# A change to a kernel

A Trainium2 kernel in raw Bass. Each change is traced through the code before it is run; then its result is given, and at the end why.

## The inputs

From the reference program:

~~~python
D_MODEL = 1024
BATCH = 1
SEQ = 512
DEPTH = 2
CTX_LEN = 256
GRID_W = 64
N_EVEN = (DEPTH + 1) // 2
N_ODD = DEPTH // 2
EPS = 1e-6
D_FOURIER = D_MODEL // 2
N_FOURIER_GROUPS = 4
FOURIER_GROUP_DIM = D_FOURIER // N_FOURIER_GROUPS
D_HYENA = D_MODEL // 2
HYENA_EMB_DIM = 33
HYENA_BANDS = (HYENA_EMB_DIM - 1) // 2
HYENA_FILTER_WIDTH = 64
HYENA_TARGET = 1e-2
HYENA_FAST_DECAY_PCT = 0.3
HYENA_SLOW_DECAY_PCT = 1.5
HYENA_MIN_DECAY = math.log(HYENA_TARGET) / HYENA_FAST_DECAY_PCT
HYENA_MAX_DECAY = math.log(HYENA_TARGET) / HYENA_SLOW_DECAY_PCT
MLA_HEADS = 16
Q_LORA_RANK = 256
KV_LORA_RANK = 128
QK_NOPE_DIM = 64
QK_ROPE_DIM = 32
V_HEAD_DIM = 64
QK_HEAD_DIM = QK_NOPE_DIM + QK_ROPE_DIM
ROPE_THETA = 10000.0
Q_BLOCK = 128
D_FF = 2816
N_MEM = 256
DA_HEADS = 4
DA_HEAD_DIM = 64
DA_V_DIM = 2 * DA_HEAD_DIM
DA_WIDTH = DA_HEADS * DA_V_DIM
HG_HEADS = 4
HG_DK = 128
HG_DV = 128
HG_WIDTH = HG_HEADS * HG_DV
HG_CHUNK = 64
HG_MIN_FORGET = 1e-20
MX_HEADS = 4
CONV_W = 3
def setup_inputs(seed=0):
    out = dict(first_inputs(seed))
    for name, value in second_inputs(seed + 1).items():
        if name != "x":
            out[name + "_2"] = value
    return out
def setup_inputs(seed=0):
    import zlib
    import numpy as np
    out = dict(_drawn_inputs(seed))
    spreads = {}
    factors = {'ctx': 3.252,
     'norm1': 7.996,
     'norm2': 33.733,
     'b_mod': 3.244,
     'ffn_conv_b': 64.0,
     'hy_conv_b': 8.0,
     'hy_filt_b1': 8.0,
     'hy_filt_b2': 8.0,
     'hy_filt_b3': 8.0,
     'hy_freq': 8.0,
     'mla_q_a_norm': 63.108,
     'mla_kv_a_norm': 64.0,
     'mla_q_norm': 58.258,
     'mla_k_norm': 64.0,
     'da_lambda_2': 3.129,
     'da_norm_g_2': 33.149,
     'hg_lb_fwd_2': 8.0,
     'hg_lb_bwd_2': 8.0,
     'hg_norm_g_2': 29.293,
     'conv_b_2': 6.651,
     'mem_2': 4.727,
     'w_mem_kv_2': 4.661}
    for name, (base, spread) in spreads.items():
        noise = np.random.default_rng([zlib.crc32(name.encode()), seed]).standard_normal(out[name].shape)
        drawn = base * np.exp(spread * noise) if base else spread * noise
        out[name] = __import__('jax').numpy.asarray(drawn.astype(out[name].dtype))
    for name, factor in factors.items():
        out[name] = (out[name] * factor).astype(out[name].dtype)
    return out
~~~

## The kernel

This version passes the check below. Parts that the changes do not touch are left out, as marked.

~~~python
import math
from contextlib import ExitStack
from functools import partial
from itertools import chain, count
import numpy as np
import concourse.bass as bass
from concourse import mybir
ALU = mybir.AluOpType
ACT = mybir.ActivationFunctionType
AX = mybir.AxisListType.X
F32 = mybir.dt.float32
F32R = mybir.dt.float32r
# ... lines 13 to 15 left out
S = 512
SC = 256
DFF = 2816
FT = DFF // 128
EPS = 1e-6
# ... lines 21 to 31 stand in the diff
               ("ffn_conv_b", 44), ("hy_conv_w", 36), ("hy_conv_b", 12), ("hy_bias", 4),
               ("mla_q_a_norm", 2), ("mla_kv_a_norm", 1), ("ln_in_g_2", 8), ("ln_in_b_2", 8),
               ("hg_lb_fwd_2", 8), ("hg_lb_bwd_2", 8), ("ln1_g_2", 16), ("ln1_b_2", 16),
               ("conv_w_2", 264), ("conv_b_2", 88), ("ln2_g_2", 16), ("ln2_b_2", 16),
               ("filt", 4)]:
    PCOLS[_n] = _at
    _at += _w
NP = _at
ROWS = {"mla_q_norm": 0, "mla_k_norm": 96, "da_norm_g_2": 192, "hg_norm_g_2": 448, "da_lambda_2": 704}
NROW = 1216
class Steps:
# ... lines 43 to 45 left out
    def up(self, *key):
        self.n += 1
        if key:
            assert Steps.counted or key not in self.value, key
            self.value[key] = self.n
        return self.sem, 1
    def at(self, *key):
        if not Steps.counted:
            return self.sem, self.value.get(key, 0)
        return self.sem, self.value[key]
    def now(self):
        return self.sem, self.n
# ... lines 58 to 68 left out
class Banks:
# ... lines 70 to 73 left out
        self.turn, self.holder, self.kept = list(range(8)), [None] * 8, set()
        self.place, self.former, self.pools = {}, {}, {}
    def claim(self, pool, n):
        self.pools[pool] = [x for x in self.turn if x not in self.kept][:n]
        self.kept.update(self.pools[pool])
    def take_in(self, pool, *key):
        b = self.pools[pool].pop(0)
        self.pools[pool].append(b)
        self.former[key], self.holder[b], self.place[key] = self.holder[b], key, b
        return b
    def release(self, pool):
        for b in self.pools.pop(pool):
            self.kept.discard(b)
            self.turn.remove(b)
            self.turn.append(b)
    def take(self, *key):
        b = next(x for x in self.turn if x not in self.kept)
        self.turn.remove(b)
        self.turn.append(b)
        self.former[key], self.holder[b] = self.holder[b], key
        self.place[key] = b
        return b
# ... lines 96 to 103 left out
    def emptied(self, key, steps, *name):
        up = steps.up(*name)
        self.empty[key] = (steps.sem, steps.n)
        return up
    def free(self, *key):
        before = self.former[key]
        if before is None:
            return None, 0
        return self.empty[before] if Steps.counted else (None, 0)
# ... lines 113 to 117 left out
class Engine:
    def __init__(self, e):
        self.e, self.met = e, {}
    def wait_ge(self, sem, value):
        if value > self.met.get(id(sem), 0):
            self.met[id(sem)] = value
            self.e.wait_ge(sem, value)
# ... lines 125 to 139 left out
        self.copy, self.activation, self.mul = e.copy, e.activation, e.mul
# ... lines 141 to 143 left out
        self.tensor_tensor, self.tensor_copy, self.memset = e.tensor_tensor, e.tensor_copy, e.memset
class Ring:
# ... lines 146 to 151 stand in the diff
    def raw(self, src, n, parts=128):
        if self.n == len(self.order):
            self.order.append((src, parts, n))
        self.n += 1
        return self.n - 1
# ... lines 157 to 163 stand in the diff
        self.ask(self.p + SPLITS)
        return self.p - 1
    def here(self, name):
        at = self.beside.setdefault(self.n, [])
        if name not in at:
            at.append(name)
    def ap(self, r):
        src, parts, n = self.order[r]
        return self.tile[0:parts, r % SLOTS, 0:n]
    def landed(self, r):
        return self.sems[r % SLOTS], 16 * (r // SLOTS + 1)
    def frees(self, r, steps, *name):
        up = steps.up(*name)
        self.freed[r] = (steps.sem, steps.n)
        return up
    def frees_too(self, r, steps):
        self.freed[r] = (steps.sem, steps.n)
class Parts:
    def __init__(self, high, low):
        self.high, self.low = high, low
# ... lines 184 to 187 left out
        self.key, self.units = key, units
        self.last, self.kt = units[-1][0], units[-1][2]
class Linear:
    def __init__(self, ring, name):
        self.ring, self.name, self.groups = ring, name, []
    def group(self, key, srcs):
        units = []
        for src, n, k0, k1 in srcs:
# ... lines 196 to 199 left out
    def rows(self, src, n0, n1, kt, per=8, k0=0, kind="n"):
        for n in range(n0, n1):
            self.group((kind, n) if kind != "n" else n,
                       [(src[n][:, (k0 + a) * 128:(k0 + min(a + per, kt)) * 128], (min(a + per, kt) - a) * 128,
                         a, min(a + per, kt)) for a in range(0, kt, per)])
        return self
    def crossed(self, src, n, kt, per):
        units = [[] for _ in range(n)]
# ... lines 208 to 214 left out
    for _ in gen:
        pass
def program(nc, dr, out):
    ctx = ExitStack()
    with ctx:
# ... lines 220 to 223 left out
        X = sb("X", [128, 8, S])
        CX = sb("CX", [128, 8, SC])
        ringt = sb("ring", [128, SLOTS, SLOT])
        pv = sb("pv", [128, NP])
        rows = sb("rows", [128, NROW])
# ... lines 229 to 236 left out
        T = sb("T", [128, NT, 512])
        WH = sb("WH", [128, SPLITS, SLOT], F32R)
        WL = sb("WL", [128, SPLITS, SLOT], F32R)
        base = (nc.sbuf_base + 31) // 32 * 32
        slab = sb("slab", [128, ARENA + 8])
        AR = nc.alloc_sbuf_tensor_at("AR", [128, ARENA], F32, offset=base)
# ... lines 243 to 258 stand in the diff
        def ps(*key):
            return PS[bank.place[key]]
        def col(name, i, parts=128):
            return pv[0:parts, PCOLS[name] + i:PCOLS[name] + i + 1]
# ... lines 263 to 273 left out
        def hx(k):
# ... lines 275 to 280 left out
            return [(dr[name][lead][c][q], 1024, 2 * q, 2 * q + 2) for q in range(4)]
        def ffn_plan(name, wname, dname, i, nst):
# ... lines 283 to 289 stand in the diff
                if p + 1 < len(sizes):
# ... lines 291 to 296 stand in the diff
        L_out = Linear(ring, "fh_out").rows(dr["fh_w_out"], 0, 8, 8)
        L_ffn0 = ffn_plan("ffn0", "ffn_w_up", "ffn_w_down", 0, 2)
        L_a = Linear(ring, "mla_a").rows(dr["mla_w_a"], 0, 3, 8)
        L_o = Linear(ring, "mla_o").rows(dr["mla_w_o"], 0, 8, 8)
        L_ffn1 = ffn_plan("ffn1", "ffn_w_up", "ffn_w_down", 1, 1)
        L_tok, L_mq, L_hg, L_hv, L_mix, L_ffb = [], [], [], [], [], []
        for l_ in range(2):
# ... lines 304 to 308 left out
            L_hg.append(Linear(ring, f"hg{l_}").rows(dr["w_in_feat"][l_], 0, 12, 8))
            t_ = Linear(ring, f"hv{l_}")
            for c_ in (3, 4):
# ... lines 312 to 336 stand in the diff
                ring.rest += 1
# ... lines 338 to 347 stand in the diff
            opened = []
            for g in pair:
                streams = ins(g)
# ... lines 351 to 353 left out
            for k in range(pair[0].kt):
                c = slice(k * 128, k * 128 + 128)
                for g, streams, bs, p in opened:
                    if k == 0:
                        pe.wait_ge(*low_done(p))
                    for i, (get, N, ready) in enumerate(streams):
# ... lines 360 to 362 left out
                        pe.wait_ge(*ready.high(k))
                        pe.matmul(o, WH[:, p % SPLITS, c], get(k)[0], k == 0, False)
                        pe.matmul(o, WL[:, p % SPLITS, c], get(k)[0], False, False)
                for g, streams, bs, p in opened:
                    for i, (get, N, ready) in enumerate(streams):
                        pe.wait_ge(*ready.low(k))
                        m = pe.matmul(PS[bs[i]][:, 0:N], WH[:, p % SPLITS, c], get(k)[1], False, k == g.kt - 1)
                    if k == g.kt - 1:
                        m.then_inc(*split.pe.up("used", p))
                yield
        def unit_pe(pe, L, g, unit, streams, bs, order=None):
            p, k0, k1 = unit
# ... lines 375 to 377 left out
            for k in order:
                c = slice((k - k0) * 128, (k - k0) * 128 + 128)
                high, low = WH[:, p % SPLITS, c], WL[:, p % SPLITS, c]
                first, last = k0 == 0 and k == order[0], k1 == g.kt and k == order[-1]
                for i, (get, N, ready) in enumerate(streams):
                    o = PS[bs[i]][:, 0:N]
                    xh, xl = get(k)
# ... lines 385 to 411 left out
        def linear_pe(pe, L, ins, beside=None, groups=None, front=0):
# ... lines 413 to 520 left out
        COLUMNS = {"in": [(c, j) for c in (4, 5, 6) for j in range(4)],
# ... lines 522 to 633 left out
                pool.tensor_copy(T[:, acc, 0:N], src).then_inc(*nm.g.up("add", name, k))
            else:
                pool.wait_ge(*nm.g.at("add", name, k - 1))
                pool.tensor_tensor(T[:, acc, 0:N], T[:, acc, 0:N], src, ALU.add).then_inc(*nm.g.up("add", name, k))
# ... lines 638 to 642 left out
        def whole_pe(pe, name, N, at, shared=None):
# ... lines 644 to 653 left out
            dve.tensor_scalar(T[:, r, 0:N], ps("sum", name)[:, 0:N], 1.0 / DD, eps, ALU.mult,
                              ALU.add).then_inc(*bank.emptied(("sum", name), nm.v, "ms", name))
# ... lines 656 to 681 left out
            def low(j):
                k, s = items[j]
                if in_pool(sts, k, s, inplace):
                    return
                hi, lo = sts[s].parts(k)
                dve.wait_ge(*nm.a.at("high", name, j))
                dve.scalar_tensor_tensor(lo, part_d(sts, j, k, s, inplace), sts[s].bias(k), hi, ALU.add,
                                         ALU.subtract).then_inc(*nm.v.up("low", name, j))
# ... lines 690 to 698 left out
                root = ps("whole", q.name)[:, 0:q.N] if q.r is None else T[:, q.r, 0:q.N]
# ... lines 700 to 750 left out
        def ln_sums_a(act, q, n, done):
            if n == 0:
                act.activation(spare[:, :], ones[:, 0:1], ACT.Sqrt).then_inc(*nm.a.up())
            act.wait_ge(*done)
            if n >= 2:
                act.wait_ge(*nm.g.at("add", q.name + "2", n - 2))
            act.activation(T[:, 4 + n % 2, :], X[:, n, :], ACT.Square).then_inc(*nm.a.up("square", q.name, n))
        def ln_sums_g(pool, q, n, done):
            if n < 7:
                gather_g(pool, q.name, n, 6, X[:, n, :], S, done)
                gather_g(pool, q.name + "2", n, 7, T[:, 4 + n % 2, :], S, nm.a.at("square", q.name, n))
# ... lines 762 to 786 left out
            dve.scalar_tensor_tensor(t, ps("sum", q.name)[:, 0:128], 1.0 / D, T[:, 2, 0:128], ALU.mult,
                                     ALU.subtract).then_inc(*bank.emptied(("sum", q.name), nm.v))
# ... lines 789 to 794 left out
        def mean_a(act, q):
            act.wait_ge(*nm.pe.at("first total", q.name))
            act.activation(T[:, 2, 0:128], ps("first", q.name)[:, 0:128], ACT.Square, scale=1.0 / D).then_inc(
                *bank.emptied(("first", q.name), nm.a, "square of mean", q.name))
            root_a(act, q.name, 128, 0)
            act.wait_ge(*nm.pe.at("mean", q.name))
            act.mul(T[:, 1, :], ps("mean", q.name)[:, :], 1.0 / D).then_inc(*nm.a.up("mean", q.name))
        def ln_g(pool, q):
            for k in range(OFF, 8):
                pool.wait_ge(*nm.a.at("mean", q.name))
                pool.tensor_tensor(X[:, k, :], X[:, k, :], T[:, 1, :], ALU.subtract).then_inc(*nm.g.up("off", q.name, k))
# ... lines 806 to 841 left out
        def conv_a(act, steps, name, dst, src, w1, b):
            act.activation(dst, src, ACT.Identity, scale=w1, bias=b).then_inc(*steps.up("conv", *name))
# ... lines 844 to 953 left out
        ORDER = ((0, 0), (0, 1), (1, 0))
# ... lines 955 to 1106 left out
            dve.reciprocal(sm[:, 192:200], ps("sizes")[:, 0:8]).then_inc(*bank.emptied(("sizes",), hy.v, "rn"))
# ... lines 1108 to 1342 left out
        def out_v(dve):
            for k in range(4, 8):
                for s in range(2):
                    hi, lo = halves[s](k)
                    dve.wait_ge(*trn.a.at("y", k, s))
                    dve.tensor_tensor(lo, y_of(k, s), hi, ALU.subtract).then_inc(*trn.v.up("low", k, s))
            for g in L_out.groups:
                residual_v(dve, L_out, g, g.key, 2, 0, 2)
        def out_g(pool):
            for s in (1, 0):
                for k in range(4):
                    hi, lo = halves[s](k)
                    pool.wait_ge(*trn.a.at("y", k, s))
                    pool.tensor_tensor(lo, y_of(k, s), hi, ALU.subtract).then_inc(*trn.g.up("low", k, s))
            for g in L_out.groups:
                rest_to(pool, g.last + 2)
                residual_g(pool, g.key, ["n1x", "n1c"])
            rest_to(pool, g.last + 3)
# ... lines 1361 to 1367 stand in the diff
        def gate_tile(L, n, s, val_conv):
            N = (S, SC)[s]
            return T[:, (2 * n + s) % 4 if L.nst == 2 else n % 2 if val_conv else n % 4, 0:N]
        def ffn_pe(pe, L, ready, beside=None):
            def ins(g):
                if g.key[0] == "up":
                    return [(halves[s], (S, SC)[s], ready(s)) for s in range(L.nst)]
                o = L.bounds[g.key[0]]
                return [(lambda k, s=s: hidden(L, o + k, s), (S, SC)[s],
                         lambda k, s=s: [fw.v.at("low", L.name, o + k, s)]) for s in range(L.nst)]
            linear_pe(pe, L, ins, beside, front=2)
        def ffn_a(act, L, cw, cb, val_conv, down_a, end=lambda: None, beside=iter(())):
            slots = 8 if L.nst == 2 else 12
            for x, g in enumerate(L.groups):
# ... lines 1382 to 1384 left out
                kind, nn = g.key
# ... lines 1386 to 1388 left out
                n, val = nn // 2, nn % 2
# ... lines 1390 to 1413 left out
        def ffn_v(dve, L, cw, val_conv, down_v, beside=iter(())):
# ... lines 1415 to 1433 left out
                        dve.tensor_tensor(d, d, d2, ALU.mult).then_inc(*fw.v.up("gated", L.name, n, s))
# ... lines 1435 to 1445 left out
        def ffn_g(pool, L, down_g, end=lambda: None):
# ... lines 1447 to 1452 left out
        def is_final(L, g):
            return g.key[0] == len(L.sizes) - 1
        def ffn1_v(dve, L, beside=iter(())):
            def down(dve, L, g):
                residual_v(dve, L, g, g.key[1], 5, L.i, L.nst)
            ffn_v(dve, L, lambda j, n: col("ffn_conv_w", 66 * L.i + 22 * j + n), False, down, beside)
        def ffn1_a(act, L, sums, beside=iter(())):
            def down(act, L, g):
                if is_final(L, g):
                    residual_a(act, L, g, g.key[1], sums)
# ... lines 1463 to 1465 left out
            def down(pool, L, g):
                if is_final(L, g):
                    residual_g(pool, g.key[1], sums)
            ffn_g(pool, L, down)
        def last_ffn_a(act, L, q, cw, cb, val_conv, beside=iter(())):
            def down(act, L, g):
                if is_final(L, g):
                    ln_sums_a(act, q, g.key[1], lin.v.at("res", L.name, g.key, 0))
            ffn_a(act, L, cw, cb, val_conv, down, lambda: mean_a(act, q), beside)
        def last_ffn_g(pool, L, q):
            def down(pool, L, g):
                if is_final(L, g):
                    ln_sums_g(pool, q, g.key[1], lin.v.at("res", L.name, g.key, 0))
            ffn_g(pool, L, down, lambda: ln_g(pool, q))
# ... lines 1480 to 1502 left out
            def ready(s):
                return parts_done("n2", sts, s)
# ... lines 1505 to 1902 left out
        def latent(heads, last_mod, front, turn, back, values, high, banks=lambda: None, end=lambda i: None):
# ... lines 1904 to 1984 left out
            def high(k):
                if k:
                    lat_low_v(dve, k - 1)
# ... lines 1988 to 1992 left out
            def high(k):
                if k < 6:
                    lat_high_a(act, k)
# ... lines 1996 to 2114 left out
        def ln_a(act, q, between=lambda: None, casts=0):
# ... lines 2116 to 2375 left out
        TOTS = {1: 4096, 2: 8192, 4: 4096, 8: 5632, 16: 6400, 32: 26624, 64: 26816, 128: 26912}
# ... lines 2377 to 2729 left out
        def mix_pe(pe, l):
            L, streams = L_mix[l], [(mixed, S, lambda k: [trn.v.at("mix", l, k)])]
# ... lines 2732 to 2755 left out
        def mix_g(pool, l, q):
            rest_to(pool, L_mix[l].groups[0].units[0][0] + 2)
            for g in L_mix[l].groups:
                rest_to(pool, g.last + 2)
# ... lines 2760 to 2772 stand in the diff
        ins_of = [ln_in, ln_2[0]]
        def tensor(pe):
            pe.wait_ge(*lds["ident"])
            pe.wait_ge(*st0.g.at("ones"))
# ... lines 2777 to 2801 left out
            for l in range(2):
                ready = parts_done(ins_of[l].name, [ins_of[l]], 0, True)
# ... lines 2804 to 2820 left out
                ln_pe(pe, ln_1[l], lin.v.at("res", L_mix[l].name, 7, 0))
                if l == 0:
                    mem_keys_pe(pe, 1, lambda: whole_pe(pe, ln_1[0].name, S, 0))
# ... lines 2824 to 2836 stand in the diff
            dve.wait_ge(*lds["masks"])
            dve.tensor_copy(masks[:, :], buf(20480, 640).bitcast(I32)).then_inc(*st0.v.up("masks"))
# ... lines 2839 to 2941 left out
        def gpsimd(pool):
            pool.memset(cs[:, :, :], 0.0).then_inc(*st0.g.up("zero"))
            pool.memset(ones[:, :], 1.0).then_inc(*st0.g.up("ones"))
# ... lines 2945 to 2958 left out
            for l in range(2):
# ... lines 2960 to 2962 left out
                rest_to(pool, g.last + 3)
                recur_in_g(pool, l)
# ... lines 2965 to 2971 stand in the diff
            sp.dma_start(X[:, :, :], dr["xT"]).then_inc(*lds["x"])
            sp.dma_start(CX[:, :, :], dr["ctxT"]).then_inc(*lds["cx"])
            sp.dma_start(buf(20480, 640).bitcast(I32), dr["masks"]).then_inc(*lds["masks"])
            for r in range(len(ring.order) + 1):
                for name in ring.beside.get(r, ()):
                    if name == "inputs":
                        sp.dma_start(rows[:, :], dr["rows"]).then_inc(*lds["rows"])
# ... lines 2979 to 2981 left out
                        sp.dma_start(wf[0:64, :], dr["filt_w"]).then_inc(*lds["fw"])
                        sp.dma_start(tabs, dr["rope1f"].rearrange("p (a b) -> p a b", a=4)).then_inc(*lds["rope"])
                    elif name == "cond in":
                        sp.wait_ge(*nm.a.at("high", "n0", 15))
                        sp.wait_ge(*nm.v.at("low", "n0", 14))
                        sp.wait_ge(*nm.g.at("low", "n0", 15))
# ... lines 2988 to 3047 left out
    for L in (S, SC):
# ... lines 3049 to 3062 left out
    for s_, L in enumerate((S, SC)):
# ... lines 3064 to 3111 left out
    arr["rows"] = _np.tile(_np.concatenate([a[n].reshape(-1) for n in ROWS])[None, :], (128, 1))
# ... lines 3113 to 3120 left out
    fw = _np.zeros((64, 192), _np.float32)
# ... lines 3122 to 3146 left out
    arr["w_down"] = tiled(a["w_down_2"])
    nc = _bacc.Bacc("TRN2", target_bir_lowering=False, num_devices=1, dynamic_dma_scratch_size=1024)
    arrays, dr = {}, {}
# ... lines 3150 to 3152 left out
        dr[name] = nc.dram_tensor(f"in_{name}", v.shape, _mybir.dt.from_np(v.dtype), kind="ExternalInput").ap()
# ... lines 3154 to 3158 left out
~~~

## The check

Each version is built for the chip and then run in the instruction-level simulator with its race detector on. The run must end, and the outputs must be finite and agree with the reference within bounds. A version can fail by a data race, a semaphore race, a deadlock, NaN or inf, wrong values, a read of memory that it has not written, or a refusal by the build. The simulator fills memory that was never written with NaN and refuses most reads of bytes that still belong to an earlier tile.

## Change 1, to the kernel above

~~~diff
--- before.py
+++ after.py
@@ -21,11 +21,12 @@
 LN_EPS = 1e-5
 GUESS = 1597463007.0
 ALPHA = 4.0 ** 0.25
-SLOTS = 9
+SLOTS = 8
 SPLITS = 3
 SLOT = 1024
 NT = 8
-ARENA = 27200
+ARENA = 28224
+FRONT = 2
 PCOLS = {}
 _at = 0
 for _n, _w in [("c", 8), ("c_ctx", 8), ("norm1", 16), ("norm2", 16), ("b_mod", 96), ("ffn_conv_w", 132),
@@ -146,6 +147,7 @@
     def __init__(self, tile, sems):
         self.tile, self.sems, self.splits = tile, sems, []
         self.order, self.place, self.freed, self.beside = [], {}, {}, {}
+        self.made, self.carried, self.named = {}, {}, {}
         self.start()
     def start(self):
         self.n, self.p, self.asked, self.cast, self.rest = 0, 0, 0, 0, 0
@@ -157,7 +159,10 @@
     def ask(self, upto):
         while self.asked < min(upto, len(self.splits)):
             src, n = self.splits[self.asked]
-            self.place[self.asked] = self.raw(src, n)
+            for key, tile in self.carried.get(self.asked, ()):
+                self.named[key] = self.raw(tile, SLOT)
+            if src is not None:
+                self.place[self.asked] = self.raw(src, n)
             self.asked += 1
     def next(self):
         self.p += 1
@@ -243,16 +248,19 @@
         FR = nc.alloc_sbuf_tensor_at("FR", [128, 12, 2, 512], F32R, offset=base)
         HX = nc.alloc_sbuf_tensor_at("HX", [128, 8, 2, S], F32R, offset=base + 4 * 12288)
         HC = nc.alloc_sbuf_tensor_at("HC", [128, 8, 2, SC], F32R, offset=base + 4 * 20480)
+        XF = [nc.alloc_sbuf_tensor_at(f"XF{k}", [128, 2, 4, 256], F32R, offset=base + 4 * o)
+              for k, o in enumerate((10240, 20480, 22528, 25600))]
         PS = [ctx.enter_context(nc.psum_tensor(f"ps{i}", [128, 512], F32)) for i in range(8)]
         bank = Banks()
         ring = Ring(ringt, [sem(f"ring{i}_landed") for i in range(SLOTS)])
         works = {}
         for w_ in ("split", "mod", "norm", "lin", "filt", "four", "hyena", "ffn", "mla", "att", "turn", "da", "mem",
-                   "hgrn", "start"):
+                   "hgrn", "start", "seven"):
             works[w_] = Work(sem, w_)
         split, mod, nm, lin, filt, four = (works[x] for x in ("split", "mod", "norm", "lin", "filt", "four"))
         hy, fw, mla, att, trn, da, mem, hg, st0 = (works[x] for x in ("hyena", "ffn", "mla", "att", "turn", "da", "mem",
                                                                      "hgrn", "start"))
+        sv = works["seven"]
         lds = {}
         for x in ("pv", "ident", "x", "cx", "rows", "masks", "pos", "invf", "z", "fw", "rope", "cond in", "cond late", "mem0", "mem1"):
             lds[x] = (sem(f"{x}_landed"), 16)
@@ -283,7 +291,7 @@
             sizes = [6, 6, 5, 5] if nst == 2 else [11, 11]
             L = Linear(ring, name)
             L.sizes, L.bounds, L.nst, L.i = sizes, [sum(sizes[:p]) for p in range(len(sizes) + 1)], nst, i
-            L.down_last = []
+            L.down_last, L.slots = [], 12 if nst == 1 else 8
             up, down = dr[wname][i], dr[dname][i]
             for p in range(len(sizes)):
                 L.rows(up, 2 * (L.bounds[p] + (p > 0)), 2 * L.bounds[p + 1], 8, kind="up")
@@ -291,6 +299,42 @@
                     L.rows(up, 2 * L.bounds[p + 1], 2 * L.bounds[p + 1] + 2, 8, kind="up")
                 L.rows(down, 0, 8, sizes[p], per=6, k0=L.bounds[p], kind=p)
                 L.down_last.append(L.groups[-1].last)
+            return L
+        def seven_plan(name, wname, dname, i):
+            L = Linear(ring, name)
+            L.sizes, L.nst, L.i, L.slots = [3, 4, 5, 5, 5], 1, i, 10
+            L.bounds = [sum(L.sizes[:p]) for p in range(len(L.sizes) + 1)]
+            up, down = dr[wname][i], dr[dname][i]
+            L.rows(up, 0, 2 * FRONT, 8, kind="up")
+            L.unit, L.downs, L.down_last = {}, {}, []
+            def made(kind, j, n, loads=()):
+                p = L.unit[kind, j] = len(ring.splits)
+                ring.splits.append((None, n))
+                ring.made[p] = (L, kind, j)
+                if loads:
+                    ring.carried[p] = [((L.name, x), up[x]) for j_ in loads for x in (2 * j_, 2 * j_ + 1)]
+            rows = [(x, n) for x in range(len(L.sizes)) for n in range(8)]
+            def some(at, n):
+                for _ in range(n):
+                    x, row = rows.pop(0)
+                    L.rows(down, row, row + 1, L.sizes[x], per=6, k0=L.bounds[x], kind=x)
+                    L.downs.setdefault(at, []).append(L.groups[-1])
+                    if row == 7:
+                        L.down_last.append(L.groups[-1].last)
+            after = dict(zip(range(4, 22), (2, 2, 2, 2, 2, 2, 2, 1, 1, 2, 2, 2, 1, 1, 1, 1, 1, 1)))
+            for j in range(FRONT, FT + 1):
+                if j < FT:
+                    made("11", j, 512, range(j, min(j + 2, FT)) if j == FRONT else range(j + 1, min(j + 2, FT)))
+                if j > FRONT:
+                    made("3 12", j - 1, 1024)
+                if j < FT:
+                    made("1 2", j, 1024)
+                else:
+                    some("between", 1)
+                if j > FRONT:
+                    made("4 22", j - 1, 1024)
+                some(j, after.get(j, 0))
+            some("end", len(rows))
             return L
         L_in = Linear(ring, "fh_in").rows(dr["fh_w_in"], 0, 2, 8)
         L_in.rows(dr["fh_w_in"], 4, 16, 8).rows(dr["fh_w_in"], 2, 4, 8)
@@ -312,25 +356,50 @@
                 t_.group(c_, chunk("w_in_tok", l_, c_))
             L_hv.append(t_)
             L_mix.append(Linear(ring, f"mix{l_}").crossed(dr["w_out"][l_], 2, 12, 6).rows(dr["w_out"][l_], 2, 8, 12, per=6))
-            L_ffb.append(ffn_plan(f"ffb{l_}", "w_up", "w_down", l_, 1))
+            L_ffb.append(seven_plan(f"ffb{l_}", "w_up", "w_down", l_))
         in_vector = {p + 2 for t_ in L_hv for g_ in t_.groups for p, _, _ in g_.units}
+        in_vector |= {p for p, (_, kind, _) in ring.made.items() if kind == "1 2"}
+        def raw_tiles(L, j):
+            return ring.named.get((L.name, 2 * j), 0), ring.named.get((L.name, 2 * j + 1), 0)
+        def unit_source(p):
+            if p not in ring.made:
+                r = ring.place.get(p, 0)
+                return ring.ap(r), ring.landed(r)
+            L, kind, j = ring.made[p]
+            gate, val = raw_tiles(L, j)
+            if kind == "11":
+                return ring.ap(gate)[:, 0:512], ring.landed(gate)
+            if kind == "3 12":
+                return ring.ap(gate), sv.v.at("sum 3", L.name, j)
+            if kind == "1 2":
+                return T[:, 4:6, :].rearrange("p a b -> p (a b)"), sv.v.at("sum 2", L.name, j)
+            return ring.ap(val), sv.v.at("sum 4", L.name, j)
+        def low_up(steps, p):
+            if p not in ring.made:
+                return ring.frees(ring.place.get(p, 0), steps, "low", p)
+            up = steps.up("low", p)
+            L, kind, j = ring.made[p]
+            if kind == "4 22":
+                for r in raw_tiles(L, j):
+                    ring.frees_too(r, steps)
+            return up
         def low_done(p):
             return (split.v if p in in_vector else split.g).at("low", p)
         def rest_v(dve, p):
-            n, r = ring.splits[p][1], ring.place.get(p, 0)
+            n = ring.splits[p][1]
             dve.wait_ge(*split.a.at("high", p))
-            dve.tensor_tensor(WL[:, p % SPLITS, 0:n], ring.ap(r), WH[:, p % SPLITS, 0:n],
-                              ALU.subtract).then_inc(*ring.frees(r, split.v, "low", p))
+            dve.tensor_tensor(WL[:, p % SPLITS, 0:n], unit_source(p)[0], WH[:, p % SPLITS, 0:n],
+                              ALU.subtract).then_inc(*low_up(split.v, p))
         def cast_to(act, upto):
             while ring.cast <= min(upto, len(ring.splits) - 1):
                 p = ring.cast
                 ring.cast += 1
                 n = ring.splits[p][1]
-                r = ring.place.get(p, 0)
-                act.wait_ge(*ring.landed(r))
+                src, ready = unit_source(p)
+                act.wait_ge(*ready)
                 if p >= SPLITS:
                     act.wait_ge(*split.pe.at("used", p - SPLITS))
-                act.copy(WH[:, p % SPLITS, 0:n], ring.ap(r)).then_inc(*split.a.up("high", p))
+                act.copy(WH[:, p % SPLITS, 0:n], src).then_inc(*split.a.up("high", p))
         def rest_to(pool, upto):
             while ring.rest <= min(upto, len(ring.splits) - 1):
                 p = ring.rest
@@ -338,10 +407,9 @@
                 if p in in_vector:
                     continue
                 n = ring.splits[p][1]
-                r = ring.place.get(p, 0)
                 pool.wait_ge(*split.a.at("high", p))
-                pool.tensor_tensor(WL[:, p % SPLITS, 0:n], ring.ap(r), WH[:, p % SPLITS, 0:n],
-                                   ALU.subtract).then_inc(*ring.frees(r, split.g, "low", p))
+                pool.tensor_tensor(WL[:, p % SPLITS, 0:n], unit_source(p)[0], WH[:, p % SPLITS, 0:n],
+                                   ALU.subtract).then_inc(*low_up(split.g, p))
         def pair_pe(pe, L, ins, pair):
             last_of(pair_pieces_pe(pe, L, ins, pair))
         def pair_pieces_pe(pe, L, ins, pair):
@@ -1361,7 +1429,7 @@
         F2 = FR[:, :, :, :].rearrange("p a b c -> p (a b c)").rearrange("p (s x) -> p s x", s=8)
         def hidden(L, n, s):
             if L.nst == 1:
-                return FR[:, n % 12, 0, :], FR[:, n % 12, 1, :]
+                return FR[:, n % L.slots, 0, :], FR[:, n % L.slots, 1, :]
             if s == 0:
                 return F2[:, n % 8, 0:512], F2[:, n % 8, 512:1024]
             return F2[:, n % 8, 1024:1280], F2[:, n % 8, 1280:1536]
@@ -2760,13 +2828,294 @@
                 ln_sums_g(pool, q, g.key, lin.v.at("res", L_mix[l].name, g.key, 0))
             ln_g(pool, q)
             rest_to(pool, g.last + 3)
+        BLOCKS = X[:, :, :].rearrange("p a (h b) -> p (a h) b", h=2)
+        RAWF = buf(6144, 4, 1024)
+        F1, F3, F2S, F4 = range(4)
+        def raw_form(k, f, n=1):
+            return RAWF[:, k, f * 256:(f + n) * 256]
+        def forms_v(dve, q):
+            for k in range(4):
+                dve.wait_ge(*nm.a.at("kept", q.name, k + 4))
+                b12, b21, b22 = BLOCKS[:, 2 * k + 1, :], BLOCKS[:, 2 * k + 8, :], BLOCKS[:, 2 * k + 9, :]
+                dve.tensor_tensor(raw_form(k, F1, 2).rearrange("p (a b) -> p a b", a=2), BLOCKS[:, 2 * k:2 * k + 10:9, :],
+                                  b12.unsqueeze(1).to_broadcast([128, 2, 256]), ALU.subtract).then_inc(*sv.v.up())
+                dve.wait_ge(*sv.v.now())
+                dve.scalar_tensor_tensor(raw_form(k, F2S), raw_form(k, F1), -1.0, b22, ALU.mult,
+                                         ALU.subtract).then_inc(*sv.v.up())
+                dve.wait_ge(*sv.v.now())
+                dve.scalar_tensor_tensor(raw_form(k, F4), raw_form(k, F2S), -1.0, b21, ALU.mult,
+                                         ALU.subtract).then_inc(*sv.v.up("forms", q.name, k))
+        def forms_a(act, q):
+            for k in range(4):
+                act.wait_ge(*sv.v.at("forms", q.name, k))
+                act.copy(XF[k][:, 0, :, :].rearrange("p a b -> p (a b)"), raw_form(k, 0, 4)).then_inc(
+                    *sv.a.up("forms", q.name, k))
+        def forms_g(pool, q):
+            for k in range(4):
+                pool.wait_ge(*sv.a.at("forms", q.name, k))
+                pool.tensor_tensor(XF[k][:, 1, :, :].rearrange("p a b -> p (a b)"), raw_form(k, 0, 4),
+                                   XF[k][:, 0, :, :].rearrange("p a b -> p (a b)"), ALU.subtract).then_inc(
+                    *sv.g.up("forms", q.name, k))
+        def block_of(r, c):
+            return lambda k: (HX[:, k + 4 * r, 0, c * 256:c * 256 + 256], HX[:, k + 4 * r, 1, c * 256:c * 256 + 256])
+        def form_of(f):
+            return lambda k: (XF[k][:, 0, f, :], XF[k][:, 1, f, :])
+        def product_pe(pe, p, at, out, x, ready=None, opens=None):
+            for k in range(4):
+                c = slice(at + k * 128, at + k * 128 + 128)
+                high, low = WH[:, p % SPLITS, c], WL[:, p % SPLITS, c]
+                xh, xl = x(k)
+                if ready is not None:
+                    for done in ready(k):
+                        pe.wait_ge(*done)
+                if k == 0 and opens == "whole bank":
+                    pe.matmul(out[0], high, HX[:, 0, 0, :], True, False)
+                else:
+                    pe.matmul(out[1], high, xh, k == 0 and opens == "half", False)
+                pe.matmul(out[1], high, xl, False, False)
+                m = pe.matmul(out[1], low, xh, False, k == 3)
+            return m
+        def left(b):
+            return PS[b][:, :], PS[b][:, 0:256]
+        def right(b):
+            return PS[b][:, :], PS[b][:, 256:512]
+        def seven_pe(pe, L, q, ready):
+            name = L.name
+            def formed(k):
+                return [sv.g.at("forms", q.name, k)]
+            def begin(kind, j):
+                p = L.unit[kind, j]
+                assert ring.next() == p
+                pe.wait_ge(*low_done(p))
+                return p
+            def down(g):
+                o = L.bounds[g.key[0]]
+                streams = [(lambda k: hidden(L, o + k, 0), S, lambda k: [fw.v.at("low", name, o + k, 0)])]
+                bs = [bank.take(name, g.key, 0)]
+                for unit in g.units:
+                    unit_pe(pe, L, g, unit, streams, bs)
+            ups = [g for g in L.groups if g.key[0] == "up"]
+            linear_pe(pe, L, lambda g: [(hx, S, ready)], groups=ups, front=2)
+            bank.claim("gate", 3)
+            bank.claim("val", 2)
+            bank.claim("five", 1)
+            A, B, C = {}, {}, {}
+            for i in range(FRONT, FT + 1):
+                j = i - 1
+                if i < FT:
+                    A[i], B[i] = bank.take_in("gate", "gate", name, i), bank.take_in("val", "val", name, i)
+                    C[i] = bank.take_in("five", "five", name, i)
+                    p = begin("11", i)
+                    if i < FRONT + 2:
+                        pe.wait_ge(*bank.free("val", name, i))
+                        pe.matmul(PS[B[i]][:, :], WH[:, p % SPLITS, 0:128], HX[:, 0, 0, :], True, True)
+                    pe.wait_ge(*bank.free("gate", name, i))
+                    product_pe(pe, p, 0, left(A[i]), block_of(0, 0), None, "whole bank").then_inc(*split.pe.up("used", p))
+                if j >= FRONT:
+                    p = begin("3 12", j)
+                    pe.wait_ge(*sv.a.at("copy 2", name, j))
+                    product_pe(pe, p, 0, right(B[j]), form_of(F3), formed).then_inc(*sv.pe.up("product 7", name, j))
+                    product_pe(pe, p, 512, left(A[j]), block_of(1, 0)).then_inc(*split.pe.up("used", p))
+                if i < FT:
+                    p = begin("1 2", i)
+                    pe.wait_ge(*bank.free("five", name, i))
+                    product_pe(pe, p, 0, left(C[i]), form_of(F1), formed, "half").then_inc(
+                        *sv.pe.up("product 5", name, i))
+                    pe.wait_ge(*sv.a.at("copy 1", name, i))
+                    product_pe(pe, p, 512, right(B[i]), form_of(F2S), formed).then_inc(*split.pe.up("used", p))
+                else:
+                    for g in L.downs["between"]:
+                        down(g)
+                if j >= FRONT:
+                    p = begin("4 22", j)
+                    pe.wait_ge(*sv.v.at("five right", name, j))
+                    product_pe(pe, p, 0, right(A[j]), block_of(1, 1)).then_inc(*sv.pe.up("product 3", name, j))
+                    pe.wait_ge(*sv.a.at("copy 3", name, j))
+                    product_pe(pe, p, 512, left(B[j]), form_of(F4), formed).then_inc(*split.pe.up("used", p))
+                for g in L.downs.get(i, ()):
+                    down(g)
+            for pool in ("five", "val", "gate"):
+                bank.release(pool)
+            for g in L.downs["end"]:
+                down(g)
+        def gate_bank(L, i):
+            return ps("gate", L.name, i)
+        def val_bank(L, i):
+            return ps("val", L.name, i)
+        def five(i):
+            return T[:, 6, i % 2 * 256:i % 2 * 256 + 256]
+        def seven_a(act, L, cw, cb, qf, q):
+            name = L.name
+            def high(n):
+                if n >= L.slots:
+                    x = max(x for x in range(len(L.sizes)) if L.bounds[x] <= n - L.slots)
+                    act.wait_ge(*split.pe.at("used", L.down_last[x]))
+                act.wait_ge(*fw.v.at("gated", name, n, 0))
+                src = T[:, n % 2, :] if n < FRONT else gate_bank(L, n)[:, :]
+                act.copy(hidden(L, n, 0)[0], src).then_inc(*fw.a.up("high", name, n, 0))
+            def used(kind, j):
+                return split.pe.at("used", L.unit[kind, j])
+            def down(g):
+                cast_to(act, g.last + 2)
+                if is_final(L, g):
+                    ln_sums_a(act, q, g.key[1], lin.v.at("res", name, g.key, 0))
+                cast_to(act, g.last + 3)
+            forms_a(act, qf)
+            for g in [g for g in L.groups if g.key[0] == "up"]:
+                n, val = g.key[1] // 2, g.key[1] % 2
+                cast_to(act, g.last + 2)
+                act.wait_ge(*split.pe.at("used", g.last))
+                conv_a(act, fw.a, (name, g.key[1], 0), T[:, 2 * val + n % 2, :], ps(name, g.key, 0)[:, :],
+                       cw(1, n + FT * val), cb(n + FT * val))
+                cast_to(act, g.last + 3)
+                if not val:
+                    act.wait_ge(*fw.v.at("conv", name, 2 * n, 0))
+                    act.activation(T[:, n % 2, :], T[:, n % 2, :], ACT.Silu).then_inc(*fw.a.up("silu", name, n, 0))
+            for i in range(FRONT, FT + 1):
+                j = i - 1
+                if FRONT < i < FT:
+                    cast_to(act, L.unit["11", i] + 3)
+                high(i - 2)
+                if i == FRONT:
+                    cast_to(act, L.unit["11", i] + 3)
+                if i < FT:
+                    act.wait_ge(*used("11", i))
+                    if i >= FRONT + 2:
+                        act.wait_ge(*bank.free("val", name, i))
+                    act.copy(val_bank(L, i)[:, 256:512], gate_bank(L, i)[:, 0:256]).then_inc(*sv.a.up("copy 1", name, i))
+                if j >= FRONT:
+                    act.wait_ge(*sv.pe.at("product 7", name, j))
+                    act.copy(val_bank(L, j)[:, 0:256], val_bank(L, j)[:, 256:512]).then_inc(*sv.a.up("copy 3", name, j))
+                    cast_to(act, L.unit["3 12", j] + 3)
+                if i < FT:
+                    act.wait_ge(*sv.pe.at("product 5", name, i))
+                    if i >= FRONT + 2:
+                        act.wait_ge(*sv.v.at("five both", name, i - 2))
+                    act.copy(five(i), ps("five", name, i)[:, 0:256]).then_inc(
+                        *bank.emptied(("five", name, i), sv.a, "copy 5", name, i))
+                    act.wait_ge(*used("1 2", i))
+                    act.copy(gate_bank(L, i)[:, 256:512], val_bank(L, i)[:, 256:512]).then_inc(
+                        *sv.a.up("copy 2", name, i))
+                    cast_to(act, L.unit["1 2", i] + 3)
+                else:
+                    for g in L.downs["between"]:
+                        down(g)
+                if j >= FRONT:
+                    act.wait_ge(*sv.pe.at("product 3", name, j))
+                    act.wait_ge(*fw.v.at("low", name, j - 2, 0))
+                    conv_a(act, fw.a, (name, 2 * j, 0), T[:, j % 2, :], gate_bank(L, j)[:, :], cw(1, j), cb(j))
+                    cast_to(act, L.unit["4 22", j] + 3)
+                    act.wait_ge(*used("4 22", j))
+                    act.wait_ge(*sv.v.at("five both", name, j))
+                    conv_a(act, fw.a, (name, 2 * j + 1, 0), T[:, 2 + j % 2, :], val_bank(L, j)[:, :], cw(1, FT + j),
+                           cb(FT + j))
+                    act.wait_ge(*fw.v.at("conv", name, 2 * j, 0))
+                    act.activation(gate_bank(L, j)[:, :], T[:, j % 2, :], ACT.Silu).then_inc(
+                        *fw.a.up("silu", name, j, 0))
+                for g in L.downs.get(i, ()):
+                    down(g)
+            high(FT - 1)
+            for g in L.downs["end"]:
+                cast_to(act, g.last + 2)
+                if is_final(L, g):
+                    ln_sums_a(act, q, g.key[1], lin.v.at("res", name, g.key, 0))
+            mean_a(act, q)
+            cast_to(act, g.last + 3)
+        def seven_v(dve, L, cw, qf, down_v):
+            name = L.name
+            def taps(n, val, src, key, d):
+                dve.wait_ge(*fw.a.at("conv", name, 2 * n + val, 0))
+                dve.scalar_tensor_tensor(d[:, 1:S], src[:, 0:S - 1], cw(0, FT * val + n), d[:, 1:S], ALU.mult,
+                                         ALU.add).then_inc(*fw.v.up())
+                dve.wait_ge(*fw.v.now())
+                up = fw.v.up("conv", name, 2 * n + val, 0) if key is None else bank.emptied(
+                    key, fw.v, "conv", name, 2 * n + val, 0)
+                dve.scalar_tensor_tensor(d[:, 0:S - 1], src[:, 1:S], cw(2, FT * val + n), d[:, 0:S - 1], ALU.mult,
+                                         ALU.add).then_inc(*up)
+            def low(n):
+                hi, lo = hidden(L, n, 0)
+                dve.wait_ge(*fw.a.at("high", name, n, 0))
+                if n < FRONT:
+                    dve.tensor_tensor(lo, T[:, n % 2, :], hi, ALU.subtract).then_inc(*fw.v.up("low", name, n, 0))
+                else:
+                    dve.tensor_tensor(lo, gate_bank(L, n)[:, :], hi, ALU.subtract).then_inc(
+                        *bank.emptied(("gate", name, n), fw.v, "low", name, n, 0))
+            def sums_1_2(j):
+                gate, val = raw_tiles(L, j)
+                dve.wait_ge(*ring.landed(val))
+                dve.tensor_tensor(T[:, 4, :], ring.ap(val)[:, 0:512], ring.ap(val)[:, 512:1024], ALU.add).then_inc(
+                    *sv.v.up("sum 1", name, j))
+                dve.wait_ge(*ring.landed(gate))
+                dve.wait_ge(*sv.v.at("sum 1", name, j))
+                dve.tensor_tensor(T[:, 5, :], T[:, 4, :], ring.ap(gate)[:, 0:512], ALU.add).then_inc(
+                    *sv.v.up("sum 2", name, j))
+            def sums_3_4(j):
+                gate, val = raw_tiles(L, j)
+                dve.wait_ge(*low_done(L.unit["11", j]))
+                dve.tensor_tensor(ring.ap(gate)[:, 0:512], ring.ap(gate)[:, 0:512], ring.ap(val)[:, 0:512],
+                                  ALU.add).then_inc(*sv.v.up("sum 3", name, j))
+                dve.wait_ge(*sv.v.at("sum 3", name, j))
+                dve.tensor_tensor(ring.ap(val)[:, 0:512], T[:, 5, :], ring.ap(gate)[:, 512:1024],
+                                  ALU.add).then_inc(*sv.v.up("sum 4", name, j))
+            sums_1_2(FRONT)
+            forms_v(dve, qf)
+            for n in range(FRONT):
+                for val in range(2):
+                    key = (name, ("up", 2 * n + val), 0)
+                    taps(n, val, ps(*key), key, T[:, 2 * val + n % 2, :])
+                dve.wait_ge(*fw.v.now())
+                dve.wait_ge(*fw.a.at("silu", name, n, 0))
+                dve.tensor_tensor(T[:, n % 2, :], T[:, n % 2, :], T[:, 2 + n % 2, :], ALU.mult).then_inc(
+                    *fw.v.up("gated", name, n, 0))
+            for i in range(FRONT, FT + 1):
+                j = i - 1
+                if i < FT:
+                    rest_v(dve, L.unit["1 2", i])
+                low(i - 2)
+                if j >= FRONT:
+                    dve.wait_ge(*sv.a.at("copy 3", name, j))
+                    dve.wait_ge(*sv.a.at("copy 5", name, j))
+                    dve.tensor_tensor(val_bank(L, j)[:, 256:512], val_bank(L, j)[:, 256:512], five(j), ALU.add).then_inc(
+                        *sv.v.up("five both", name, j))
+                if i < FT:
+                    sums_3_4(i)
+                if i + 1 < FT:
+                    sums_1_2(i + 1)
+                if i < FT:
+                    dve.wait_ge(*sv.a.at("copy 2", name, i))
+                    dve.wait_ge(*sv.a.at("copy 5", name, i))
+                    dve.tensor_tensor(gate_bank(L, i)[:, 256:512], gate_bank(L, i)[:, 256:512], five(i),
+                                      ALU.add).then_inc(*sv.v.up("five right", name, i))
+                else:
+                    for g in L.downs["between"]:
+                        down_v(dve, L, g)
+                if j >= FRONT:
+                    taps(j, 0, gate_bank(L, j), None, T[:, j % 2, :])
+                    taps(j, 1, val_bank(L, j), ("val", name, j), T[:, 2 + j % 2, :])
+                    dve.wait_ge(*fw.v.now())
+                    dve.wait_ge(*fw.a.at("silu", name, j, 0))
+                    dve.scalar_tensor_tensor(gate_bank(L, j)[:, :], T[:, 2 + j % 2, :], -1.0, gate_bank(L, j)[:, :],
+                                             ALU.mult, ALU.mult).then_inc(*fw.v.up("gated", name, j, 0))
+                for g in L.downs.get(i, ()):
+                    down_v(dve, L, g)
+            low(FT - 1)
+            for g in L.downs["end"]:
+                down_v(dve, L, g)
+        def seven_g(pool, L, qf, q):
+            forms_g(pool, qf)
+            for g in L.downs["end"]:
+                rest_to(pool, g.last + 2)
+                if is_final(L, g):
+                    ln_sums_g(pool, q, g.key[1], lin.v.at("res", L.name, g.key, 0))
+            ln_g(pool, q)
+            rest_to(pool, g.last + 3)
         def ffb_v(dve, l, kept):
             def down(dve, L, g):
                 plus_v(dve, L, g, g.key[1], g.key[0] == 0, kept)
-            ffn_v(dve, L_ffb[l], lambda j, n: col("conv_w_2", 132 * l + 44 * j + n), True, down)
+            seven_v(dve, L_ffb[l], lambda j, n: col("conv_w_2", 132 * l + 44 * j + n), ln_1[l], down)
         def ffb_a(act, l):
-            last_ffn_a(act, L_ffb[l], ln_2[l], lambda j, n: col("conv_w_2", 132 * l + 44 * j + n),
-                       lambda n: col("conv_b_2", 44 * l + n), True)
+            seven_a(act, L_ffb[l], lambda j, n: col("conv_w_2", 132 * l + 44 * j + n),
+                    lambda n: col("conv_b_2", 44 * l + n), ln_1[l], ln_2[l])
         ln_in = ln_stream("ln_in", "ln_in_g_2", "ln_in_b_2", 0)
         ln_1 = [ln_stream(f"ln1_{l}", "ln1_g_2", "ln1_b_2", 8 * l) for l in range(2)]
         ln_2 = [ln_stream(f"ln2_{l}", "ln2_g_2", "ln2_b_2", 8 * l) for l in range(2)]
@@ -2824,13 +3173,16 @@
                 else:
                     whole_pe(pe, ln_1[1].name, S, 0)
                 ready1 = parts_done(ln_1[l].name, [ln_1[l]], 0, True)
-                ffn_pe(pe, L_ffb[l], lambda s: ready1)
+                seven_pe(pe, L_ffb[l], ln_1[l], ready1)
                 ln_pe(pe, ln_2[l], lin.v.at("res", L_ffb[l].name, L_ffb[l].groups[-1].key, 0))
                 if l == 0:
                     mem_values_pe(pe, 1, lambda: whole_pe(pe, ln_2[0].name, S, 0))
             whole_pe(pe, ln_2[1].name, S, 0)
         def vector(dve):
             dve.wait_ge(*lds["pv"])
+            for l in range(2):
+                b = pv[:, PCOLS["conv_b_2"] + 44 * l + FT + FRONT:PCOLS["conv_b_2"] + 44 * l + 2 * FT]
+                dve.tensor_scalar(b, b, -1.0, None, ALU.mult).then_inc(*st0.v.up("bias", l))
             dve.wait_ge(*lds["ident"])
             dve.tensor_reduce(pick[:, :], ident[:, :].rearrange("p (g s) -> p s g", g=4), AX,
                               ALU.add).then_inc(*mod.v.up("pick"))
@@ -2965,7 +3317,7 @@
                 none_ = Nothing()
                 recurrence(none_, none_, lambda lev, h: level_g(pool, l, lev, h), none_, none_, lambda h: iter(()), none_)
                 mix_g(pool, l, ln_1[l])
-                last_ffn_g(pool, L_ffb[l], ln_2[l])
+                seven_g(pool, L_ffb[l], ln_1[l], ln_2[l])
         def sync(sp):
             sp.dma_start(pv[:, :], dr["pv"]).then_inc(*lds["pv"])
             sp.dma_start(ident[:, :], dr["ident"]).then_inc(*lds["ident"])
~~~

### Trace

1. The hunks in order.
 - Constants: `SLOTS` 9→8, `ARENA` 27200→28224, `FRONT = 2`.
 - Ring: `made`, `carried` and `named`; `ask` loads carried raw tiles and skips made units.
 - New `XF[0..3]` in the arena and new `sv` semaphores.
 - `seven_plan` replaces `ffn_plan` for ffb. `unit_source` and `low_up` replace the direct ring reads, and the "1 2" lows go to the vector queue.
 - `hidden` uses `L.slots`.
 - New `forms_*` and `seven_*` for the four engines. They use pools gate (3 banks), val (2) and five (1), and T rows 0-6, with row 7 through `ln_sums_g`.
 - Part of `conv_b_2` in `pv` is negated. The callers are swapped.

2. Space. The ring gives back 1024·4 = 4096 B per partition and the arena takes (28224−27200)·4 = 4096 B, so the total is unchanged. `XF` occupies floats 10240-12288, 20480-22528, 22528-24576 and 25600-27648, all below 28224. `HX` is 12288-20480. Ten FR slots end at 10240, so XF0 lies over slots 10 and 11, which `n % L.slots` never names. RAWF is 6144-10240, slots 6-9. Slot 6 is first written by `high(6)` at i=8, long after PE waited on `sv.g.at("forms", ...)`. Most of what else uses 20480-27648 is in omitted lines.

3. Algebra. With G1, G2 the gate halves and V1, V2 the value halves: sum1=V1+V2, sum2=sum1+G1, sum3=G1+V1, sum4=sum2+G2. The slice `2*k:2*k+10:9` names blocks 2k and 2k+9, so F1=B11−B12 and F3=B22−B12. Then F2S=−F1−B22 and F4=−F2S−B21=B11−B12+B22−B21. This is the seven-product scheme with the value rows negated. The gate bank gets P1+P2 on the left and P1+P6+P5+P3 on the right. The val bank gets P1+P6+P7+P4 and P1+P6+P7+P5, equal to minus the value result. The bias for n≥2 is negated (`FT + FRONT` to `2 * FT`), the taps are linear, and `-1.0` in "gated" restores the sign. The fronts n=0,1 keep the plain bias. Whether X after "kept" equals what HX splits is in omitted lines.

4. Do accumulations land on ACT- or DVE-written PSUM with the bit set? The PSUM page says such writes leave the bits alone and a later matmul adds where they are set. At i=2 and 3 PE runs a 512-column `True, True` matmul in each val bank. The two banks then stay claimed and no later start flag reaches them, so their bits stay set through i=21. In a gate bank the `"whole bank"` matmul sets all 512 columns each trip. Its stray right half is replaced by copy 2 before P3. The "five" bank opens with a start flag each time.

5. Data order over one middle trip, i=10, j=9. P1 of 10 ends at used("11",10); copy 1 follows; P6 waits for copy 1. P7 of 9 waits for copy 2; copy 3 waits for product 7; P4 waits for copy 3; P3 waits for "five right". Gate conv waits for product 3, val conv for used("4 22") and "five both". Silu overwrites the gate bank only after the conv-9 taps. `low` empties gate 9 at i=11; gate 12 takes that bank at i=12. T row 6 halves are rewritten after "five both" of i−2. T0/T1 are rewritten after low of j−2.

6. Raw tiles. sum 3 overwrites gate[0:512] after `low_done("11")`, itself behind the high copy. sum 4 rewrites val[0:512], last read by sum 3 on the same queue, with a wait. T4 and T5 are rewritten only after `rest_v("1 2", i)` at the trip's start and sum 4. Both raws are freed by the low of "4 22", after the "3 12" low on the same queue.

7. Can the 8 slots lock? With two downs per trip, gate j+2 is 8 tiles after gate j, so it waits for low("4 22", j). DVE needs it at `sums_1_2(j+2)` in trip j+1. That low needs sum 4 of j (trip j) and used("11", j+1). The latter needs gate j−2 emptied by `low(j-2)` in trip j. Nothing there needs the blocked DVE instruction. First trip: "11" 2, "1 2" 2 and "11" 3 are cast by the end of the last up group's `cast_to(g.last + 3)`; `high(0)` comes before the cast of "3 12" 2, whose sum 3 stands after `low(0)` on DVE. That order closes too.

8. Downs. `after` sums to 28, "between" adds 1, and 11 remain for "end", including all eight of chunk 4, which matches `seven_g` handling `is_final` only there. Chunk 1 starts at i=8 and needs hidden 6, given by `low(6)` at i=8. Chunk 2 starts at i=13 and needs 11; chunk 3 starts at i=18 and needs 16. Slot reuse: `high(17)` at i=19 waits for chunk 2, finished at i=17, and `high(13)` at i=15 for chunk 1, finished at i=12.

9. Operands. Each DVE instruction takes one PSUM input (`five` and `d` are SBUF); the GpSimd forms are SBUF only; each matmul stays in one bank with at most 512 columns.

10. Do two engines meet in one bank? "five both" of j works on val[256:512] while P4 of j writes val[0:256]. PE's waits before P4 are "five right" (earlier on DVE), copy 3 and the low; none covers "five both". At i=3, P2 of tile 2 writes gate[0:256] with nothing after "five right" of tile 2 either, since "3 12" 2 was cast early. The columns are disjoint, so no byte is shared. The PSUM page calls a simultaneous touch of one bank and quadrant a collision on the chip. In time, P5, P6 and P3 stand between copy 3 and P4, and P7 stands between copy 2 and P2, so the short DVE add is usually over first. This gap remains open.

11. Weighing. Bytes, values, slots and waits agree; step 10 is the one unordered pair, disjoint in bytes and separated by at least a whole product in normal timing. The riskiest new access is P6 accumulating onto the ACT copy of P1, closed by `pe.wait_ge(*sv.a.at("copy 1", name, i))` and the initial bit-setting matmul. The forecast is a pass, with a PSUM bank conflict as the main alternative.

Verdict before the run: it passes the check (chance of passing: 63 in 100).

### Result

The version failed with a data race.

~~~text
PsumBankConflict: PSUM bank conflict (core 0): PE WRITE(ps2) and the earlier DVE WRITE(ps2) both use PSUM bank 2, partitions 0-31, and nothing orders them: the earlier instruction is DVE instruction #1811 and engine PE is only synchronized with DVE instructions through #1807.
Prior Instruction I-23083 : DVE TensorTensor wait:S[seven_scalar]>=7 out=[dt.float32@ps2_set+256:[[512, 128], [1, 256]]] in=[dt.float32@ps2_set+256:[[512, 128], [1, 256]], dt.float32@T_set+3072:[[4096, 128], [1, 256]]] op=AluOpType.add  update:S[seven_vector]++1
Current Instruction I-12303 :  PE Matmult out=[dt.float32@ps2_set:[[512, 128], [1, 256]]] in=[dt.float32r@HX_51_set+4096:[[8192, 128], [1, 256]], dt.float32r@WH_set+512:[[3072, 128], [1, 128]]] start_tensor_calc=False stop_tensor_calc=False tile_size=(128, 128) tile_position=(0, 0) 
~~~

## Trying a fix

Step 10 found this: DVE #1811, adding `five(2)` (T+3072) at ps2+256, is "five right" of tile 2; the PE write at ps2+0 with HX+4096 is its P2, synchronized only through #1807. P2 must wait for "five right", and P4 for "five both".

~~~diff
--- before.py
+++ after.py
@@ -2916,4 +2916,5 @@
                     pe.wait_ge(*sv.a.at("copy 2", name, j))
                     product_pe(pe, p, 0, right(B[j]), form_of(F3), formed).then_inc(*sv.pe.up("product 7", name, j))
+                    pe.wait_ge(*sv.v.at("five right", name, j))
                     product_pe(pe, p, 512, left(A[j]), block_of(1, 0)).then_inc(*split.pe.up("used", p))
                 if i < FT:
@@ -2932,4 +2933,5 @@
                     product_pe(pe, p, 0, right(A[j]), block_of(1, 1)).then_inc(*sv.pe.up("product 3", name, j))
                     pe.wait_ge(*sv.a.at("copy 3", name, j))
+                    pe.wait_ge(*sv.v.at("five both", name, j))
                     product_pe(pe, p, 512, left(B[j]), form_of(F4), formed).then_inc(*split.pe.up("used", p))
                 for g in L.downs.get(i, ()):
~~~

Both DVE adds now end before PE writes their bank again. The new risk is a deadlock. "five right" of j ends DVE's trip-j sums and needs only copies 2 and 5 and tiles freed by low("4 22", j-1), all before P2 of j. "five both" of j needs copies 3 and 5 and `low(j-1)`, none of them behind P4. No count or space changes. A later fault hidden behind this stop is the main remaining risk. Chance of passing: 80 in 100.

The patched version passed the check.

The run confirms that the two waits remove the reported pair and that the schedule still ends with right values; it was not run on a chip. This cures the fault. It gives up any overlap of these adds with P2 or P4, and leaves the waits before P3 and on copy 3 redundant. The wait before P4 was not tested alone. The forecast's "needs only copies 2 and 5 and tiles" is too narrow: `sums_3_4(j)`, earlier on DVE, also waits for `low_done(L.unit["11", j])`, and `rest_v`, `low(j-2)` and "five both" of j-1, before it in trip j, wait for ACT. All of these also come before P2 of j, so the conclusion stands.

## Why change 1 failed

The PSUM page of the Trainium skill forbids two engines in one bank and quadrant at once, whatever the columns. An overlap on a chip raises `PSUM_COLLISION` and mostly drops the DVE write. PE's wait for copy 2 does not order the add, which only waits for the same copy. Before the change, the printed matmul code gathered each product of this block in its bank by matmuls alone; the lines that read it out are left out here.

The trace in hindsight. Step 10 found the reported pair and then discounted it: "the short DVE add is usually over first". Step 11 repeated this as "disjoint in bytes and separated by at least a whole product in normal timing". Both let column distance or elapsed time stand in for order. The check looks for an ordering edge, so the waits that step 10 had listed already decided the case. Step 11 also miscounted in calling this "the one unordered pair": step 10 had named two.

The timing argument is weak by its own terms too. On DVE, `sums_1_2(i + 1)` stands before "five right" and waits on `ring.landed(val)`, so the add can be held while PE runs P7.

The other pair, "five both" against P4, lacked an order by the same rule, and the patched version closes it as well. The recounts in steps 7 and 8 hold.

To carry over. When PE accumulates into one half of a PSUM bank while DVE or ACT updates the other, look for an order, by one wait or by a chain of waits, between that engine's last access and the next matmul into the same bank and quadrant. Disjoint columns, or a shared wait on a third engine's earlier copy, give no order.
